# A change to a kernel

A Trainium2 kernel in Tile. Each change is traced through the code before it is run; then its result is given, and at the end why.

## The inputs

From the reference program:

~~~python
D_MODEL = 1024
BATCH = 1
SEQ = 256
DEPTH = 1
CTX_LEN = 256
GRID_W = 64
GLA_HEADS = 4
GLA_DK = 128
GLA_DV = 256
GLA_RANK = 16
GLA_TAU = 16.0
GLA_CHUNK = 64
GLA_QK = GLA_HEADS * GLA_DK
GLA_V = GLA_HEADS * GLA_DV
RET_HEADS = 4
RET_DK = 128
RET_DV = 256
RET_CHUNK = 128
RET_QK = RET_HEADS * RET_DK
RET_V = RET_HEADS * RET_DV
ROPE_BASE = 10000.0
N_GROUPS = 4
EXPERTS_PER_GROUP = 8
N_EXPERTS = N_GROUPS * EXPERTS_PER_GROUP
TOP_K = 2
EXPERT_FF = 256
MOE_BLOCK = 128
NORM_EPS = 1e-6
IN_SPLITS = (GLA_QK, GLA_QK, GLA_V, GLA_V, GLA_RANK, GLA_RANK,
             RET_QK, RET_QK, RET_V, RET_V, D_MODEL, D_MODEL)
IN_WIDTH = sum(IN_SPLITS)
HEAD_DIM = 64
ROPE_THETA = 10000.0
EPS = 1e-6
ATTN_SCALE = HEAD_DIM ** -0.5
Q_BLOCK = 128
DSA_HEADS = 8
DSA_Q_RANK = 256
DSA_KV_RANK = 128
IDX_HEADS = 8
IDX_DIM = 64
IDX_SCALE = IDX_HEADS ** -0.5 * IDX_DIM ** -0.5
DSA_TOPK_MAX = 256
NSA_HEADS = 8
NSA_KV_HEADS = 2
NSA_GROUP = NSA_HEADS // NSA_KV_HEADS
CMP_BLOCK = 32
def setup_inputs(seed=0):
    out = dict(first_inputs(seed))
    for name, value in second_inputs(seed + 1).items():
        if name != "x":
            out[name + "_2"] = value
    return out
def setup_inputs(seed=0):
    import zlib
    import numpy as np
    out = dict(_drawn_inputs(seed))
    spreads = {}
    factors = {'b_router_group': 8.0,
     'b_router_expert': 2.759,
     'norm1_g_2': 2.772,
     'dsa_cq_g_2': 3.261,
     'dsa_ckv_g_2': 8.0,
     'idx_k_ln_g_2': 3.867,
     'idx_k_ln_b_2': 4.706,
     'dsa_qn_g_2': 8.0,
     'dsa_kn_g_2': 8.0,
     'nsa_cmp_pe_2': 8.0,
     'nsa_qn_g_2': 8.0,
     'nsa_kn_g_2': 8.0,
     'norm2_g_2': 8.0,
     'mem_norm_g_2': 8.0,
     'xq_norm_g_2': 8.0,
     'xk_norm_g_2': 8.0,
     'norm3_g_2': 9.602}
    for name, (base, spread) in spreads.items():
        noise = np.random.default_rng([zlib.crc32(name.encode()), seed]).standard_normal(out[name].shape)
        drawn = base * np.exp(spread * noise) if base else spread * noise
        out[name] = __import__('jax').numpy.asarray(drawn.astype(out[name].dtype))
    for name, factor in factors.items():
        out[name] = (out[name] * factor).astype(out[name].dtype)
    return out
~~~

## The kernel

This version passes the check below. Parts that the changes do not touch are left out, as marked.

~~~python
import math
from contextlib import ExitStack, nullcontext
import numpy as np
import concourse.bass as bass
import concourse.tile as tile
from concourse import mybir
F32 = mybir.dt.float32
F32R = mybir.dt.float32r
U8 = mybir.dt.uint8
I32 = mybir.dt.int32
AF = mybir.ActivationFunctionType
ALU = mybir.AluOpType
# ... lines 13 to 15 left out
T = 256
# ... lines 17 to 19 left out
FIXED = 8
# ... lines 21 to 29 left out
        self.at, self.parts, self.n = {}, [], 0
    def add(self, name, a):
        a = np.asarray(a, dtype=np.float32).reshape(128, -1)
        self.at[name] = (self.n, a.shape[1])
# ... lines 34 to 36 left out
        return np.ascontiguousarray(np.concatenate(self.parts, axis=1))
# ... lines 38 to 89 left out
    same = np.tile(np.eye(32, dtype=np.float32), (4, 4))
# ... lines 91 to 110 left out
    for nm in ('norm1', 'norm2', 'norm3'):
# ... lines 112 to 115 left out
    for nm in ('dsa_qn_g', 'nsa_qn_g'):
# ... lines 117 to 131 left out
    slot = np.zeros((128, 2, 2, 4))
# ... lines 133 to 204 left out
    at = {'smalls': pk.at, 'mconst': mk.at, 'const2': ck.at}
# ... lines 206 to 211 left out
class Kern:
    def __init__(self, tc, I, out, at, dump=None):
        self.tc, self.nc, self.I, self.out, self.at = tc, tc.nc, I, out, at
# ... lines 215 to 224 left out
        return (pool or self.ring).tile([128, 2048], F32, tag="w", name="wt")
    def load_w(self, name, *idx, pool=None):
        t = self.wtile(pool)
        src = self.I[name]
        for i in idx:
            src = src[i]
        self.nc.sync.dma_start(out=t, in_=src)
        return t
    def split(self, src, n=1024, into=None, after=(None, None), engine=None):
        nc = self.nc
        hi, lo = into or [self.hl.tile([128, n], F32R, tag=p, name=p) for p in ("hi", "lo")]
# ... lines 236 to 240 left out
    def w_step(self, k, parts, streams, outs, off=0):
        nc = self.nc
        hi, lo = parts[k // 4]
# ... lines 244 to 251 left out
    def x_step(self, k, parts, streams, outs):
        nc = self.nc
        hi, lo = parts[k // 4]
        c = slice(k % 4 * 256, k % 4 * 256 + 256)
        for (xh, xl), ps in zip(streams, outs):
# ... lines 257 to 262 left out
    def proj_w(self, name, i, streams, tag="ps", off=0, wt=None, parts=None, lows=(None, None)):
        wt = self.load_w(name, i) if wt is None else wt
        outs = [self.bank("pw", tag) for _ in streams]
        parts = parts or []
# ... lines 267 to 271 left out
    def proj_w2(self, name, idx, stream, tags, off=0):
        wts = [self.load_w(name, i) for i in idx]
        outs = [self.bank("pw", t) for t in tags]
        parts = [[], []]
# ... lines 276 to 281 left out
    def proj_x(self, name, i, streams, tag="ps", wt=None, parts=None, lows=(None, None)):
        wt = self.load_w(name, i) if wt is None else wt
        outs = [self.bank("px", tag) for _ in streams]
        parts = parts or []
        for k in range(8):
            if k // 4 == len(parts):
                parts.append(self.split(wt[:, k * 256:(k + 4) * 256], engine=lows[k // 4]))
            self.x_step(k, parts, streams, outs)
        return outs
# ... lines 291 to 296 left out
    def parts_chunk(self, src, c, gain, hi, lo, off=0, tag=None):
        nc = self.nc
        ps = self.bank("tp", tag or "tp")
# ... lines 300 to 303 left out
        for kk in range(2):
# ... lines 305 to 308 left out
            last = nc.scalar.mul(hi[:, d, :], p, g), nc.vector.scalar_tensor_tensor(lo[:, d, :], p, g, hi[:, d, :].bitcast(F32), op0=ALU.mult, op1=ALU.subtract)
# ... lines 310 to 323 left out
    def run(self, upto=3):
        tc, nc = self.tc, self.nc
        with ExitStack() as es:
# ... lines 327 to 329 left out
            self.ring = ent(tc.tile_pool(name="ring", bufs=3))
# ... lines 331 to 340 left out
            R = dict(side="right", reuse_waits="tile")
# ... lines 342 to 364 left out
                            with tc.tile_pool(name="b2", bufs=1, **R) as P:
# ... lines 366 to 379 left out
        ps = self.bank("ada", "tp")
# ... lines 381 to 427 left out
    def mixer(self, PA, PB, PC):
        tc, nc, I = self.tc, self.nc, self.I
# ... lines 430 to 448 left out
        wada, wt = [], [self.wtile() for _ in range(3)]
# ... lines 450 to 458 left out
        wlr, same = wlrs[:, 0:256].rearrange("p (k n) -> p k n", k=8), wlrs[:, 256:384]
# ... lines 460 to 463 left out
        def normed(r, src, tag, last=None):
# ... lines 465 to 472 left out
            for t in range(2):
                last = v.tensor_scalar(xn[:, t, :], src[:, t, :], rs[:, t:t + 1], None, op0=ALU.mult).ins
            hf = tb([128, 8, 256], tag, name="hf")
# ... lines 476 to 489 left out
        last = normed(1, cx, "M1")
# ... lines 491 to 503 left out
        parts = [[], [], []]
        outs = [[self.bank(("pw", "pw", "px")[i]) for _ in range(2)] for i in range(3)]
        def chunk(c, after=None):
# ... lines 507 to 514 left out
            for r in range(2):
                hf = xT[r]
                for k in (2 * c, 2 * c + 1):
                    if r and k % 2:
                        nc.scalar.activation(hf[:, k, :], hf[:, k, :], AF.Identity, scale=sA[:, k, r:r + 1], bias=ada[:, k, r:r + 1])
                    else:
                        (nc.gpsimd if r else v).tensor_scalar(hf[:, k, :], hf[:, k, :], sA[:, k, r:r + 1], ada[:, k, r:r + 1],
                                                              op0=ALU.mult, op1=ALU.add)
                a = nc.scalar.copy(S[r][0][:, s, :], hf[:, s, :]).ins
                b = v.tensor_tensor(S[r][1][:, s, :], hf[:, s, :], S[r][0][:, s, :].bitcast(F32), op=ALU.subtract).ins
            return a, b
        def part(i, hh, after=(None, None)):
            parts[i].append(self.split(wt[i][:, hh * 1024:(hh + 1) * 1024], into=places[2 * i + hh], after=after,
                                       engine=nc.gpsimd if (i, hh) == (1, 1) else None))
        def products(c, i):
            for k in (2 * c, 2 * c + 1):
                (self.x_step if i == 2 else self.w_step)(k, parts[i], [SC, SL], outs[i])
        part(0, 0)
        last = chunk(0, self.low)
        with tc.issue_after(last[0]):
            for evac in evacs:
                evac()
        part(1, 0, last)
        products(0, 0)
        last = chunk(1)
        products(0, 1)
        products(1, 0)
        part(2, 0, last)
        part(0, 1, last)
        last = chunk(2)
# ... lines 545 to 547 left out
        part(1, 1, last)
# ... lines 549 to 556 left out
        for kk in range(2):
            for j in range(4):
                k = kk * 4 + j
                for r, hf in ((0, lhf), (1, chf)):
                    nc.tensor.matmul(lr_ps[32 * j:32 * j + 32, r * 256:(r + 1) * 256], lhsT=wlr[:, k, :],
                                     rhs=hf[:, k, :], start=kk == 0 and r == 0, stop=kk == 1 and r == 1)
# ... lines 563 to 568 left out
        nc.gpsimd.tensor_tensor(lrwx[64:128], lrw[64:128], lrwx[64:128].bitcast(F32), op=ALU.subtract)
        nc.scalar.copy(lrx, lr_all)
        for a in (32, 96):
            v.tensor_tensor(lrx[a:a + 32], lr_all[a:a + 32], lrx[a:a + 32].bitcast(F32), op=ALU.subtract)
# ... lines 573 to 588 left out
        gate = nc.gpsimd.memset(xcc[:, :, 0:1], 0.0).ins
# ... lines 590 to 593 left out
        def vproj(base, names, tags, done=None):
# ... lines 595 to 597 left out
            for c in range(4):
                pc, pl = done if done and c == 0 else self.proj_x('w1', base + c, [SC, SL], lows=(None, None) if base == 4 else (PO, None))
                nc.scalar.copy(b[:, :, c * 256:(c + 1) * 256], pc.rearrange("p (t n) -> p t n", t=2))
                v.tensor_copy(a[:, :, c * 256:(c + 1) * 256], pl.rearrange("p (t n) -> p t n", t=2))
                yield
# ... lines 603 to 622 left out
        def sums(r):
            for i in range(8):
                v.tensor_tensor_scan(xx[r][:, i, 1:257], mn[r][:, i, :], xx[r][:, i, 1:257], 0.0, op0=ALU.add, op1=ALU.subtract)
        sums(0)
        self.dump("xcl", xcl[:, :, 0:257])
        for c in range(2):
            pl, = self.proj_w('w1', 2 + c, [SL])
            late = nc.scalar.mul(QK[:, 2 * c:2 * c + 2, 0, :], pl.rearrange("p (h t) -> p h t", h=2), 128.0 ** -0.5).ins
        def gla_states():
# ... lines 632 to 634 left out
            for d in range(2):
# ... lines 636 to 647 left out
                yield
# ... lines 649 to 651 left out
            yield
        def gla_levels():
            STs, SXs, qxs = [], [], []
            for hp in range(2):
# ... lines 656 to 660 left out
                for li, w in enumerate([128] + LEVELS + [0]):
                    if w:
# ... lines 663 to 672 left out
                        sub(Ev[:, :, 0, :, w:], xFs[:, :, :, w:], mF, op=ALU.subtract)
                        sub(Ev[:, :, 0, :, :w], mB, xB0[:, :, :, :w], op=ALU.subtract)
                        sub(Ev[:, :, 1, :, :w], mF, xFs[:, :, :, :w], op=ALU.subtract)
                        sub(Ev[:, :, 1, :, w:], xB0[:, :, :, w:], mB, op=ALU.subtract)
# ... lines 677 to 694 left out
                    yield
# ... lines 696 to 698 left out
        def gla_out():
# ... lines 700 to 702 left out
            for hp in range(2):
# ... lines 704 to 708 left out
                for h in range(2):
                    v.tensor_scalar(qx[:, 1, h, :], xB[:, h, 0:256], xB[:, h, 256:257], None, op0=ALU.subtract)
# ... lines 711 to 713 left out
                for i in range(2):
# ... lines 715 to 729 left out
                    yield
            self.dump("og", og)
            st['rg'] = self.rstd(ssg.rearrange("p a b -> p (a b)"), 8, 1.0 / 256, "rsg")
        def ret():
# ... lines 734 to 746 left out
            yield
# ... lines 748 to 750 left out
            yield
            rQ, rK, rvl = st['rQ'], st['rK'], st['rvl']
            for u in (rK, rQ):
# ... lines 754 to 761 left out
                yield
# ... lines 763 to 767 left out
            for j in range(2):
# ... lines 769 to 775 left out
                yield
            orr = st['orr'] = ta([128, 2, D], "O8", name="orr")
            mv = st['mv'] = self.small.tile([128, 4, 2, 2], F32, tag="mv", name="mv", bufs=1)
            for c in range(2):
                for i in range(2):
# ... lines 781 to 796 left out
                    yield
# ... lines 798 to 800 left out
        with tc.issue_after(gate):
            nc.gpsimd.dma_start(out=self.crow, in_=I['crow'].to_broadcast([128, D]))
        for k in range(2):
            tr = tb([128, 512], "t2", name="ctr", bufs=2)
            cr = self.crow[:, k * 512:(k + 1) * 512]
            with tc.issue_after(late):
# ... lines 807 to 809 left out
        def both():
            yield from self.ada_steps(1)
            yield from self.ada_steps(2)
# ... lines 813 to 823 left out
        for c in range(2):
            pc, pl = self.proj_w('w1', 8 + c, [SC, SL])
            nc.scalar.mul(rK[:, 2 * c:2 * c + 2, :], pl.rearrange("p (h t) -> p h t", h=2), 128.0 ** -0.5)
# ... lines 827 to 829 left out
            nc.scalar.mul(rkc[:, 2 * c:2 * c + 2, :], pc.rearrange("p (h t) -> p h t", h=2), 128.0 ** -0.5)
# ... lines 831 to 843 left out
        bg = ret()
        def gates(which, base, gain, hi, lo):
# ... lines 846 to 850 left out
            for c in range(4):
                pl, = self.proj_x('w1', base + c, [SL], lows=(None, PO) if which == 'g' else (PO, None))
                pv = pl.rearrange("p (t n) -> p t n", t=2)
                pull(bg, 2 if which == "g" else 3)
# ... lines 855 to 858 left out
                yield c, sg, gn
        hi, lo = (tb([128, 8, 256], "h1" + n, F32R, name="oTg") for n in "hl")
        og = st['og']
        for c, sg, gn in gates("g", 16, None, hi, lo):
# ... lines 863 to 865 left out
            if c:
                self.parts_chunk(og, c - 1, gn, hi, lo)
        self.og_parts = (hi, lo)
        sgs = []
        srg = ta([128, 2, D], "B8", name="srg")
        for c, sg, _ in gates("r", 20, None, None, None):
            if c == 0:
                self.parts_chunk(og, 3, gn, hi, lo)
            nc.gpsimd.tensor_copy(srg[:, :, c * 256:(c + 1) * 256], sg)
        pull(bg, 99)
        hi, lo = (tb([128, 8, 256], "R" + n, F32R, name="oTr") for n in "12")
        orr, mv, rr = st['orr'], st['mv'], st['rr']
        def gated(c):
            cs = slice(c * 256, (c + 1) * 256)
            for i in range(2):
                v.tensor_scalar(orr[:, i, cs], orr[:, i, cs], mv[:, c, i, 0:1], rr[:, 2 * c + i:2 * c + i + 1], op0=ALU.subtract, op1=ALU.mult)
            v.tensor_tensor(orr[:, :, cs], orr[:, :, cs], srg[:, :, cs], op=ALU.mult)
        self.or_parts = (hi, lo)
        self.ths = []
        for which in range(2):
            th = tb([128, 8, 256], "M%d" % which, name="th")
            for c in range(4):
                pl, = self.proj_w('w1', 24 + 4 * which + c, [SL])
                nc.scalar.activation(th[:, 2 * c:2 * c + 2, :], pl.rearrange("p (b t) -> p b t", b=2), AF.Tanh, scale=0.5)
                if which == 0:
                    gated(c)
                    if c:
                        self.parts_chunk(orr, c - 1, 0.5, hi, lo)
                elif c == 0:
                    self.parts_chunk(orr, 3, 0.5, hi, lo)
# ... lines 896 to 909 left out
    def merge(self, PB, PC):
        nc, I, v, ada = self.nc, self.I, self.nc.vector, self.ada
# ... lines 912 to 921 left out
        self.early = [next(self.loads) for _ in range(2)]
# ... lines 923 to 925 left out
        for c in range(4):
# ... lines 927 to 935 left out
            v.tensor_tensor(yl[:, s, :], y, yh[:, s, :].bitcast(F32), op=ALU.subtract)
# ... lines 937 to 940 left out
        self.held = self.tc.alloc_tile_pool(name="held", bufs=1, reuse_waits="tile")
# ... lines 942 to 950 left out
        w2 = [self.load_w('w2', 8), self.load_w('w2', 9)]
        more(2)
        for c in range(4):
            po, = self.proj_x('w2', 8 + c, [(yh, yl)], wt=w2[c])
            last = self.last
            if c < 2:
                w2.append(self.load_w('w2', 10 + c))
# ... lines 958 to 964 left out
            if c > 1:
                with self.tc.issue_after(last):
# ... lines 967 to 969 left out
        with self.tc.issue_after(last):
# ... lines 971 to 976 left out
    def expert_loads(self):
        order = [('memT',), ('wxkv', 0)]
# ... lines 979 to 993 left out
        for i, o in enumerate(order):
            n = i % 15
            pool = self.ring2 if n < 8 else self.ring3 if n < 12 else self.ring
            if i < 2:
                yield self.load_w(*o, pool=pool)
# ... lines 999 to 1006 left out
            yield t
    def router_logits(self, hf):
# ... lines 1009 to 1021 left out
        def turned(c):
            self.sumsq_chunk(h, c, ss, also=c == 3)
            for kk in range(2):
# ... lines 1025 to 1028 left out
                if kk:
                    self.last_turn = v.tensor_scalar(hf[:, k, :], ps[:, 0:256], A2[:, k:k + 1], None, op0=ALU.mult).ins
                else:
                    nc.scalar.mul(hf[:, k, :], ps[:, 0:256], A2[:, k:k + 1])
        def logits(c):
            if c == 0:
                self.rt = self.bank("rt")
            for k in (2 * c, 2 * c + 1):
                for t in range(2):
                    self.last_logit = nc.tensor.matmul(self.rt[:, t * 64:t * 64 + 36], lhsT=hf[:, k, t * 128:(t + 1) * 128],
                                                       rhs=wr[:, k, :], start=k == 0 and t == 0, stop=k == 7 and t == 1).ins
        return turned, logits
    def memory_keys(self, hf, wt, tag):
# ... lines 1042 to 1049 stand in the diff
        ss = S.tile([128, 2, 4], F32, tag="ssm", name="ssm", bufs=1)
# ... lines 1051 to 1060 stand in the diff
        r2 = S.tile([128, 2], F32, tag="rsm2", name="rsm2", bufs=1)
        v.tensor_tensor(r2, r, r, op=ALU.mult)
        def post(ps):
            sq = tiles("sq", F32)
            nc.scalar.activation(sq, ps, AF.Square)
# ... lines 1066 to 1068 left out
            km = tiles("sq", F32)
            for t in range(2):
                for h in range(2):
                    cs = slice(t * 256 + h * 128, t * 256 + h * 128 + 128)
                    nc.scalar.mul(km[:, cs], ps[:, cs], f[:, t, h:h + 1])
            return km
        def turned(c, km):
# ... lines 1076 to 1079 left out
            nc.scalar.mul(self.xkT[:, 2 * c:2 * c + 2, :], pt.rearrange("p (h m) -> p h m", h=2), self.sm('xk_norm'))
        km = post(self.k0)
        yield
        pull(self.memory_keys(hf, self.load_w('wxkv', 1), "bg"), 99)
        turned(0, km)
        km = post(self.keys)
# ... lines 1086 to 1101 stand in the diff
    def onehot(self, P, pos, i64, g):
        OH = P.tile([128, 2, 256], F32R, name="OH", tag="OH")
        equal = self.nc.vector.tensor_tensor
        for t in range(2):
            if 4 * g < FIXED:
                b = [128, 4, 64]
                ins = equal(OH[:, t].rearrange("p (e s) -> p e s", e=4), pos[:, t, 4 * g:4 * g + 4].unsqueeze(2).to_broadcast(b),
# ... lines 1109 to 1115 left out
            for j in (1, 2):
                b = [128, 2, 32]
                ins = equal(o[:, :, 32 + 32 * j:64 + 32 * j], q[:, :, j:j + 1].to_broadcast(b), i64[:, None, 0:32].to_broadcast(b), op=ALU.is_equal)
        return OH, ins.ins
    def moe(self, P):
        tc, nc, I, ada, h = self.tc, self.nc, self.I, self.ada, self.h
        S, v = self.small, nc.vector
        self.ahead += [next(self.loads) for _ in range(3)]
        for i, (tag, bufs) in enumerate((("aux", 1), ("XT", 2))):
            self.ahead.insert(4 + i, P.tile([128, 2 * D], F32, name="w0", tag=tag, bufs=bufs))
            nc.sync.dma_start(out=self.ahead[4 + i], in_=I['wgu'][2 + i, 0])
        def tiles(n):
            self.ahead += [next(self.loads) for _ in range(n - len(self.ahead))]
            r, self.ahead = self.ahead[:n], self.ahead[n:]
            return r
        mr, mcol, A2, B2 = self.mr, self.mcol, self.A2, self.B2
        i64, keyrow, rankrow = mr[:, 36:100], mr[:, 100:132], mr[:, 132:164]
        def st(name, *shape):
            return S.tile([128] + list(shape), F32, tag=name, name=name, bufs=1)
# ... lines 1135 to 1141 stand in the diff
        tri, ones = (P.tile([128, 128], F32R, name=n, tag="hid", bufs=2) for n in ("tri", "ones"))
        nc.scalar.copy(tri, mcol('tri'))
        nc.scalar.copy(ones, self.ones)
        with tc.issue_after(self.last_turn):
# ... lines 1146 to 1168 left out
        chosen = v.tensor_scalar(A, Lr, -3.2e38, None, op0=ALU.is_lt).ins
        xh = P.tile([128, 2, D], F32R, name="xh", tag="xh")
        xl = P.tile([128, 2, D], F32R, name="xl", tag="xl")
        def low(c):
            cs = slice(c * 256, (c + 1) * 256)
            for t in range(2):
                v.scalar_tensor_tensor(xl[:, t, cs], h[:, t, cs], rs[:, t:t + 1], xh[:, t, cs].bitcast(F32), op0=ALU.mult, op1=ALU.subtract)
        for c in range(4):
            cs = slice(c * 256, (c + 1) * 256)
            for t in range(2):
                nc.scalar.mul(xh[:, t, cs], h[:, t, cs], rs[:, t:t + 1])
        with tc.issue_after(chosen):
            low(0)
        with tc.issue_after(self.last_logit):
            pull(keys, 9)
        ps = self.bank("pos", "tp")
        for t in range(2):
            nc.tensor.matmul(ps[:, t * 32:(t + 1) * 32], lhsT=tri, rhs=A[:, t, :], start=True, stop=t == 0)
        placed = nc.tensor.matmul(ps[:, 32:64], lhsT=ones, rhs=A[:, 0, :], start=False, stop=True).ins
# ... lines 1188 to 1190 left out
        with tc.issue_after(placed):
            pull(keys, 99)
        nc.scalar.copy(self.k0, self.keys)
        OHs = {0: self.onehot(P, pos, i64, 0)}
        with tc.issue_after(OHs[0][1]):
# ... lines 1196 to 1198 left out
        with tc.issue_after(chosen):
            v.tensor_tensor(ge, L[:, :, 0:4], gm.to_broadcast([128, 2, 4]), op=ALU.subtract)
# ... lines 1201 to 1206 left out
        v.tensor_tensor(ex, m2, m1, op=ALU.subtract)
# ... lines 1208 to 1223 left out
        def order():
# ... lines 1225 to 1256 left out
            v.tensor_tensor(Wr[:, :, 1, :], Wp, Wr[:, :, 0, :].bitcast(F32), op=ALU.subtract)
            v.tensor_tensor(cnt, cnt, cap, op=ALU.subtract)
# ... lines 1259 to 1268 left out
        def gather(g):
# ... lines 1270 to 1273 left out
            mask = smask[more].rearrange("p a (h e) -> p a h e", h=2)
            XT = P.tile([128, 8, 256], F32, name="XT", tag="XT", bufs=2)
            res = G[g] = [XT]
            for k2 in range(4):
# ... lines 1278 to 1291 left out
                if k2 % 2:
                    yield
# ... lines 1294 to 1307 left out
            v.tensor_tensor(wm.rearrange("p a (h e) -> p a h e", h=2), wv, mask, op=ALU.mult)
# ... lines 1309 to 1311 left out
            yield
        def by_turns(steps):
            last = None
            for step in steps:
                with tc.issue_after(last) if last else nullcontext():
                    last = step().ins
            return last
# ... lines 1319 to 1329 left out
        def experts(n, pr, XT, before):
            pg = self.bank("gu")
            gu(pg, pr, XT, 0, tiles(n))
            before = turn(before)
            gu(pg, pr, XT, 1, tiles(n))
# ... lines 1335 to 1342 left out
        def down(n, pr, hT, ws, yh, yl):
            wts = tiles(n)
# ... lines 1345 to 1349 left out
            for nh in range(2):
# ... lines 1351 to 1354 left out
                v.tensor_tensor(yl[:, pr, c], y, yh[:, pr, c].bitcast(F32), op=ALU.subtract)
# ... lines 1356 to 1370 left out
        wts = [tiles(2) for _ in range(3)]
# ... lines 1372 to 1374 left out
        with tc.issue_after(first):
# ... lines 1376 to 1382 left out
        last = FIXED // 2 + (32 - FIXED) // 3
        many = [2] * (FIXED // 2) + [3] * ((32 - FIXED) // 3)
        for p in range(1, last + 1):
            g, pr = divmod(p, 2)
            if p == 1:
                gu(pgs[1], 1, cur[0], 1, tiles(2))
                hT = turn(pend[0])
                hid = gated(pgs[1])
            elif p < last:
# ... lines 1392 to 1396 left out
            def ahead():
                if p < last - 1 and pr:
# ... lines 1399 to 1414 left out
        tc, nc, I, v, h = self.tc, self.nc, self.I, self.nc.vector, self.h
# ... lines 1416 to 1459 left out
    def fold(self, ss, m, n, s, s2, post, tag, later=False):
# ... lines 1461 to 1465 left out
        def last():
# ... lines 1467 to 1469 left out
        return last if later else last()
    def proj_o(self, wt, hi, lo, banks, start, stop):
        nc = self.nc
        for half in range(2):
            whi, wlo = self.split(wt[:, half * 1024:(half + 1) * 1024])
            for kk in range(2):
                k = 2 * half + kk
                w = slice(kk * 512, (kk + 1) * 512)
                for t in range(2):
                    s = slice(t * 128, (t + 1) * 128)
                    nc.tensor.matmul(banks[t], lhsT=hi[:, k, s], rhs=whi[:, w], start=start and k == 0, stop=False)
                    nc.tensor.matmul(banks[t], lhsT=hi[:, k, s], rhs=wlo[:, w], start=False, stop=False)
                    nc.tensor.matmul(banks[t], lhsT=lo[:, k, s], rhs=whi[:, w], start=False, stop=stop and k == 3)
    def second(self, P):
        nc, I, v, S, x = self.nc, self.I, self.nc.vector, self.small, self.h
        def til(shape, tag, dt=F32, name=None, bufs=1):
            return P.tile(shape, dt, tag=tag, name=name or tag, bufs=bufs)
        w3 = [self.load_w('w3', 0)]
        nfin = til([128, D], "nfin")
        nc.sync.dma_start(out=nfin, in_=I['nfin'].to_broadcast([128, D]))
        w3.append(self.load_w('w3', 1))
# ... lines 1491 to 1496 left out
        w3.append(self.load_w('w3', 2))
        wt = self.load_w('wq2')
# ... lines 1499 to 1503 left out
        hi, lo = self.fh, self.fl
        w30 = [self.split(w3[0][:, 0:1024], engine=nc.gpsimd)]
        lasts = []
        for c in range(4):
            last = self.parts_chunk(x, c, gain, hi, lo, tag=("tp", "bg")[c // 2])
            lasts.append(last)
# ... lines 1510 to 1515 left out
        with self.tc.issue_after(last[1]):
            for t in range(2):
                v.tensor_tensor(u[:, t], x[:, t], nfin, op=ALU.mult)
        with self.tc.issue_after(last[0]):
            for i, src in enumerate((x, u)):
                for t in range(2):
                    j = til([128, D], "q8", name="junk")
# ... lines 1523 to 1531 left out
        pcq, = self.proj_w('w3', 0, [(hi, lo)], wt=w3[0], parts=w30)
        ch, cl = til([128, 2, 256], "ch", F32R), til([128, 2, 256], "cl", F32R)
        for k in range(2):
            g = self.sm('cq_g')[:, k:k + 1]
            p = pcq[:, k * 256:(k + 1) * 256]
            nc.scalar.mul(ch[:, k], p, g)
            v.scalar_tensor_tensor(cl[:, k], p, g, ch[:, k].bitcast(F32), op0=ALU.mult, op1=ALU.subtract)
        sq = til(sq512, "s5", name="sq", bufs=5)
        nc.scalar.activation(sq, pcq, AF.Square)
        pm, = self.proj_x('w3', 1, [(hi, lo)], wt=w3[1], parts=w31)
        ps = self.bank("cqs", "bg")
# ... lines 1543 to 1546 left out
        scq = self.fold(ps[:, 0:2].unsqueeze(2), 1, 256, r12, q12, 1.0, "scq")
        scq = scq.rearrange("p t m -> p (t m)")
        ms = til([128, 2, 256], "ms")
        nc.scalar.copy(ms, pm.rearrange("p (t n) -> p t n", t=2))
        ckv, kix, wix, gns = ms[:, :, 0:128], ms[:, :, 128:192], ms[:, :, 192:200], ms[:, :, 200:224]
# ... lines 1552 to 1558 stand in the diff
        def qproj(w, tag):
            banks = [self.bank("pq", tag) for _ in range(2)]
            for c in range(4):
                o = banks[c // 2][:, (c % 2) * 256:(c % 2) * 256 + 256]
                s = slice(w * 512 + c * 128, w * 512 + c * 128 + 128)
# ... lines 1564 to 1569 left out
        def rope_T(ps, b, dst, cs, sn, tag):
            raw = til(sq512, "s5", name="raw", bufs=5)
            nc.scalar.copy(raw, ps)
            pr = self.bank("rot", "tp")
            nc.tensor.matmul(pr, lhsT=cc('perm'), rhs=raw, start=True, stop=True)
# ... lines 1575 to 1588 left out
        def kT(src, nm, tag):
            d = til([128, 256], "K" + nm)
# ... lines 1591 to 1595 left out
        def knorm(kv, n, nm):
# ... lines 1597 to 1602 left out
            rotate(kr, kv, (tabs[nm][:, 0], tabs[nm][:, 1]), [2, n, 64], "swk2")
# ... lines 1604 to 1607 left out
        def queries(banks, nm, s, s2):
            qT = til([128, 4, 256], "T" + nm)
            sps = self.bank("qss", "bg")
            for b in range(2):
                rope_T(banks[b], b, qT, tabs[nm][:, 0], tabs[nm][:, 1], "bg")
# ... lines 1613 to 1619 left out
            f = self.fold(sps[:, 0:16].rearrange("p (t m) -> p t m", t=2), 8, 64, s, s2, 0.125, "f" + nm, later=True)
            def factors():
                g = f()
                fp = S.tile([128, 2, 8], F32, tag="fp" + nm, name="fp", bufs=1)
# ... lines 1624 to 1626 left out
            return qT, factors
        pc, = self.proj_w('w3', 2, [(hi, lo)], wt=w3[2])
        wparts = [self.split(wt[:, k * 1024:(k + 1) * 1024]) for k in range(2)]
        rrow = til([128, 256], "s5", name="rrow", bufs=5)
        self.bcast_cols(r12, rrow, tag="bg")
        pqi = qproj(1, "ps")
        pt = self.bank("ckT", "bg")
# ... lines 1634 to 1636 left out
        nc.scalar.mul(cT, pt[:, 0:256], self.sm('ckv_g'))
# ... lines 1638 to 1658 left out
        qiT = til([128, 4, 256], "Tqi")
# ... lines 1660 to 1662 left out
        for t in range(2):
            v.tensor_scalar(kn[:, t, 0], kix[:, t], mv[:, t, 0:1], rk[:, t], op0=ALU.subtract, op1=ALU.mult)
# ... lines 1665 to 1674 left out
        for i, nm in enumerate(('kd', 'ks', 'kw')):
            tb = til([128, 2, 2, 64], "tab" + nm)
            for o in range(2):
                gr = row[:, i * 128 + o * 64:i * 128 + o * 64 + 64]
                with self.tc.issue_after(self.pow):
                    nc.gpsimd.tensor_tensor(tb[:, o], rope[:, o], gr[:, None, :].to_broadcast([128, 2, 64]), op=ALU.mult)
            tabs[nm] = tb
        tbc = til([128, 2, 64], "tabkc")
        with self.tc.issue_after(self.pow):
            nc.gpsimd.tensor_tensor(tbc, cc('ropec').rearrange("p (o d) -> p o d", o=2), row[:, 384:512].rearrange("p (o d) -> p o d", o=2), op=ALU.mult)
        for nm in ('dsa_qn_g', 'nsa_qn_g'):
            tb = til([128, 2, 256], "tab" + nm)
            for o, src in enumerate(('cosT', 'sinT')):
                nc.scalar.mul(tb[:, o], cc(src), self.sm(nm)[:, o:o + 1])
            tabs[nm] = tb
        pqd = qproj(0, "ps")
        pk = self.bank("kvd", "bg")
# ... lines 1692 to 1694 left out
        for t in range(2):
            nc.scalar.mul(kv[:, t].rearrange("p o d -> p (o d)"), pk[:, t * 128:(t + 1) * 128], skv[:, t])
# ... lines 1697 to 1700 left out
        qdT, fd = queries(pqd, 'dsa_qn_g', scq, s2c)
        kiT = kT(ki2, "ki", "ps")
        wcmp = til([128, 32, 64], "pT", name="wcmp", bufs=2)
# ... lines 1704 to 1707 left out
        Xl = til([128, 32, 2, 16], "q8", name="Xl")
# ... lines 1709 to 1713 left out
        pc = self.bank("cmp", "bg")
# ... lines 1715 to 1723 left out
        def full(i, nm):
            pb, = self.proj_x('w3', 3 + i, [(hi, lo)])
            kv2 = til([128, 2, 2, 2, 64], "kv" + nm)
            for t in range(2):
                nc.scalar.mul(kv2[:, t].rearrange("p o g d -> p (o g d)"), pb[:, t * 256:(t + 1) * 256], r12[:, t:t + 1])
            kvs.append([knorm(kv2[:, :, 0], 2, nm), kv2])
        kdT = kT(kd2, 'kd', "bg")
        full(0, 'ks')
        mem_steps(1)
# ... lines 1733 to 1735 left out
        dmask = {}
        for t in (1, 0):
# ... lines 1738 to 1742 left out
            for c0 in range(0, 4, nh):
                banks = [self.bank("ix") for _ in range(2)]
                for c in range(nh):
                    for j, ps in enumerate(banks):
                        with self.tc.issue_after(cmp_.ins):
                            nc.tensor.matmul(ps[:, c * n:(c + 1) * n], lhsT=qiT[64 * j:64 * j + 64, c0 + c, t * 128:(t + 1) * 128],
                                             rhs=kiT[64 * j:64 * j + 64, 0:n], start=True, stop=True)
                for j, ps in enumerate(banks):
                    rl = til(sq512, "s5", name="rl", bufs=5)
                    nc.scalar.activation(rl, ps, AF.Relu)
                    for c in range(nh):
                        h = 2 * (c0 + c) + j
# ... lines 1755 to 1761 left out
            big = til([128, n], "bg%d" % t, name="bg")
            with self.tc.issue_after(self.pow):
# ... lines 1764 to 1771 left out
            dm = dmask[t] = til([128, n], "dm%d" % t, F32R, name="dm")
            v.scalar_tensor_tensor(dm, ac, -1e30, cmask[:, m0], op0=ALU.add, op1=ALU.min)
        mem_steps(1)
        full(1, 'kw')
        kvs[0][0] = kT(kvs[0][0], 'ks', "bg")
# ... lines 1777 to 1787 left out
        mem_steps(1)
        pqn = []
        for c in range(2):
            p, = self.proj_w('w3', 5 + c, [(hi, lo)], tag="ps")
            pqn.append(p)
        kvs[1][0] = kT(kvs[1][0], 'kw', "bg")
        pt = self.bank("kbT", "bg")
# ... lines 1795 to 1797 left out
        pt = self.bank("vbd", "bg")
# ... lines 1799 to 1802 left out
        for t in range(2):
            nc.scalar.mul(x[:, t], u[:, t], r1[:, t:t + 1])
        self.dump("x2", x)
        cmr = til([128, 256], "cmr", F32R)
        nc.scalar.copy(cmr, cmask)
# ... lines 1808 to 1814 stand in the diff
            mx = S.tile([128, 8], F32, tag="mx", name="mx")
            sums = S.tile([128, 8], F32, tag="sums", name="sums")
            for c0 in range(0, 4, nh):
                banks = [self.bank("sc") for _ in range(2)]
                for ps in banks:
                    nc.tensor.matmul(ps.rearrange("p (c s) -> p c s", c=nh), lhsT=idr, rhs=mask[:, None, :].to_broadcast([128, nh, n]),
# ... lines 1821 to 1828 stand in the diff
                    v.scalar_tensor_tensor(mx[:, hs], mx[:, hs], -1.0, f[:, t, hs], op0=ALU.mult, op1=ALU.mult)
                    for c in range(nh):
                        h = 4 * j + c0 + c
                        nc.scalar.activation(sm[:, h], ps[:, c * n:(c + 1) * n], AF.Exp, scale=f[:, t, h:h + 1], bias=mx[:, h:h + 1],
                                             accum_out=sums[:, h:h + 1])
            v.tensor_scalar(sums, sums, 1e-30, None, op0=ALU.max)
            rc = S.tile([128, 8], F32, tag="rc", name="rc")
            v.reciprocal(rc, sums)
            if gate is not None:
                v.tensor_tensor(rc.rearrange("p (j c) -> p j c", j=2), rc.rearrange("p (j c) -> p j c", j=2),
                                gate.rearrange("p (c j) -> p j c", j=2), op=ALU.mult)
            return sm, rc, t
        def turn(sm, rc, t):
            pT = til([128, t + 1, 2, 512], "pT", name="pT", bufs=2)
            for j in range(2):
# ... lines 1844 to 1846 left out
                for s_ in range(t + 1):
                    ps = self.bank("pT", "tp")
                    for c in range(4):
                        nc.tensor.transpose(ps[:, c * 128:(c + 1) * 128], sm[:, 4 * j + c, s_ * 128:(s_ + 1) * 128], self.ident)
                    if j:
                        v.tensor_copy(pT[:, s_, j], ps)
                    else:
                        nc.scalar.copy(pT[:, s_, j], ps)
            return pT
        mh, ml = self.fh, self.fl
        def mix(po, c0, t):
            pv = po.rearrange("p (c q) -> p c q", c=4)
            s = (slice(None), slice(c0, c0 + 4), slice(t * 128, (t + 1) * 128))
            nc.scalar.copy(mh[s], pv)
            v.tensor_tensor(ml[s], pv, mh[s].bitcast(F32), op=ALU.subtract)
        nm4, n01 = cc('nmask').rearrange("p (t n) -> p t n", t=2), cc('n01').rearrange("p (t n) -> p t n", t=2)
        def compressed(t):
            ps = self.bank("cs", "bg")
# ... lines 1865 to 1873 left out
            v.tensor_tensor(pcm, pcm, mx.unsqueeze(2).to_broadcast(bc), op=ALU.subtract)
# ... lines 1875 to 1883 left out
            pt = self.bank("pcT", "bg")
# ... lines 1885 to 1889 left out
        def nsa(t, b):
            if not late:
                late.append(fn())
            sm = scores(qnT, kvs[b][0], t, cmr[:, 128 - 128 * t:256], late[0], gt[:, t, :, 1 + b])
            yield
            if b == 0:
                pcT = compressed(t)
            pT = turn(*sm)
            if b == 0:
                pos[t] = self.bank("on", "bg")
                for c in range(4):
                    nc.tensor.matmul(pos[t][:, c * 128:(c + 1) * 128], lhsT=vb[:, c, :], rhs=pcT, start=c == 0, stop=False)
            for s_ in range(t + 1):
                for j in range(2):
                    nc.tensor.matmul(pos[t][64 * j:64 * j + 64, :], lhsT=kvs[b][1][:, s_, 1, j, :], rhs=pT[:, s_, j],
                                     start=False, stop=b == 1 and s_ == t)
            if b == 1:
# ... lines 1907 to 1913 stand in the diff
            for s_ in range(t + 1):
                for j in range(2):
                    nc.tensor.matmul(po[64 * j:64 * j + 64, :], lhsT=vd[:, s_, :], rhs=pT[:, s_, j], start=s_ == 0, stop=s_ == t)
            mix(po, 0, t)
            yield
# ... lines 1919 to 1925 left out
        for nh in range(2):
            self.proj_o(self.load_w('wo2', 1, nh), mh[:, 0:4], ml[:, 0:4], acc[nh], True, False)
# ... lines 1928 to 1933 left out
            for c in (2 * nh, 2 * nh + 1):
                self.parts_chunk(x, c, gain, fh, fl, off)
                self.sumsq_chunk(x, c, ss)
        for nh in range(2):
# ... lines 1938 to 1944 stand in the diff
        xqT = til([128, 4, 256], "Tqi", name="xqT")
        sps = self.bank("xss", "bg")
        pns = self.proj_w2('wxq', (0, 1), (fh, fl), ("ps", "ps"))
        for c in range(2):
            pn = pns[c]
            nc.scalar.mul(xqT[:, 2 * c:2 * c + 2], pn.rearrange("p (h t) -> p h t", h=2), self.sm('xq_norm'))
            sq = til(sq512, "s5", name="sq", bufs=5)
            nc.scalar.activation(sq, pn, AF.Square)
            for hh in range(2):
                for t in range(2):
                    o = t * 4 + 2 * c + hh
                    nc.tensor.matmul(sps[:, o:o + 1], lhsT=sq[:, hh * 256 + t * 128:hh * 256 + t * 128 + 128], rhs=self.ones[:, 0:1],
                                     start=True, stop=True)
        fx = self.fold(sps[:, 0:8].rearrange("p (t m) -> p t m", t=2), 4, 128, rx, rx2, 128.0 ** -0.5, "fx")
        oh, ol = til([128, 4, 256], "Tdsa_qn_g", F32R, name="oh"), til([128, 4, 256], "Tnsa_qn_g", F32R, name="ol")
        def xscores(t):
            sm = til([128, 4, 256], "sm", name="xsm", bufs=2)
            mx = S.tile([128, 4], F32, tag="mx4", name="mx4")
            sums = S.tile([128, 4], F32, tag="sums4", name="sums4")
            for c in range(2):
                ps = self.bank("xs")
                for j in range(2):
                    h = 2 * c + j
                    nc.tensor.matmul(ps[:, j * 256:(j + 1) * 256], lhsT=xqT[:, h, t * 128:(t + 1) * 128], rhs=self.xkT[:, h, :],
                                     start=True, stop=True)
                hs = slice(2 * c, 2 * c + 2)
                v.tensor_reduce(mx[:, hs], ps.rearrange("p (j s) -> p j s", j=2), op=ALU.max, axis=AX.X)
                v.scalar_tensor_tensor(mx[:, hs], mx[:, hs], -1.0, fx[:, t, hs], op0=ALU.mult, op1=ALU.mult)
                for j in range(2):
                    h = 2 * c + j
# ... lines 1975 to 1983 stand in the diff
            for h in range(4):
                v.tensor_scalar(sm[:, h], sm[:, h], rc[:, h:h + 1], None, op0=ALU.mult)
            pT = til([128, 2, 512], "pT", name="xpT", bufs=2)
            for m in range(2):
# ... lines 1988 to 1990 left out
                (nc.scalar.copy if m else v.tensor_copy)(pT[:, m], ps)
            po = self.bank("xo", "bg")
            for h in range(4):
                for m in range(2):
                    nc.tensor.matmul(po[:, h * 128:(h + 1) * 128], lhsT=self.xv[:, m, h * 128:(h + 1) * 128],
                                     rhs=pT[:, m, h * 128:(h + 1) * 128], start=m == 0, stop=m == 1)
            pv, s = po.rearrange("p (h q) -> p h q", h=4), slice(t * 128, (t + 1) * 128)
            nc.scalar.copy(oh[:, :, s], pv)
            v.tensor_tensor(ol[:, :, s], pv, oh[:, :, s].bitcast(F32), op=ALU.subtract)
        self.s4 = S.tile([128, 2, 4], F32, tag="s4", name="s4", bufs=1)
        for nh in range(2):
            po = [self.bank("xo2") for _ in range(2)]
            self.proj_o(self.load_w('wxo', nh), oh, ol, po, True, True)
            add_rows(nh, po, self.sm('norm3'), self.s4, 0)
        self.dump("x4", x)
    def mlp(self, P):
        nc, I, v, x = self.nc, self.I, self.nc.vector, self.h
        def til(shape, tag, dt=F32, name=None, bufs=1):
            return P.tile(shape, dt, tag=tag, name=name or tag, bufs=bufs)
        acc = [[self.bank("acc") for _ in range(2)] for _ in range(2)]
        def first(c, pi=None):
# ... lines 2012 to 2020 left out
            v.tensor_tensor(rlo, rl, rh.bitcast(F32), op=ALU.subtract)
            return rh, rlo
        def second(c, rh, rlo):
            wt = self.load_w('wfo', c)
            for k in range(2):
                whi, wlo = self.split(wt[:, k * 1024:(k + 1) * 1024])
                for t in range(2):
                    s = slice(t * 128, (t + 1) * 128)
                    for nh in range(2):
                        w = slice(nh * 512, (nh + 1) * 512)
                        a = acc[t][nh]
                        last = c == 15 and k == 1
                        nc.tensor.matmul(a, lhsT=rh[:, k, s], rhs=whi[:, w], start=c == 0 and k == 0, stop=False)
                        nc.tensor.matmul(a, lhsT=rh[:, k, s], rhs=wlo[:, w], start=False, stop=False)
                        nc.tensor.matmul(a, lhsT=rlo[:, k, s], rhs=whi[:, w], start=False, stop=last)
        ahead = [first(c, p) for c, p in enumerate(self.proj_w2('wfi', (0, 1), (self.fh, self.fl), ("bg", "bg")))]
# ... lines 2037 to 2048 left out
def kernel(**inputs):
    import concourse.bacc as bacc
    from concourse.bass_utils import run_bass_kernel_spmd
    arrays, at = prepare(inputs)
# ... lines 2053 to 2059 left out
~~~

## The check

Each version is built for the chip and then run in the instruction-level simulator with its race detector on. The run must end, and the outputs must be finite and agree with the reference within bounds. A version can fail by a data race, a semaphore race, a deadlock, NaN or inf, wrong values, a read of memory that it has not written, or a refusal by the build. The simulator fills memory that was never written with NaN and refuses most reads of bytes that still belong to an earlier tile. Tile gives a tile its slot at its first write; tiles of one tag take their slots in the order in which the code first writes them, while other ready work may be reordered; a deadlock over slots is found when the kernel is built. The race detector takes semaphore waits and drains, with what follows from them, as order. Queue order serves between TensorE's matmuls and transposes, except in the row-tile case below; on another engine it does not order a compute instruction's write after an earlier compute instruction's read, whatever the distance. It also counts as data races, when nothing orders them, two engines on one PSUM bank and 32-partition quadrant, reads included; two matmuls from different row tiles of one tiling mode into one bank and quadrant; and two Pool instructions in which different Q7 cores both read or both write the same 16 partitions, the cores being counted from each operand's start partition. A wait on an engine's compute instruction covers its earlier compute instructions. Most reads of SBUF or PSUM bytes last written under another tensor's name are refused, padding included.

## Change 1, to the kernel above

~~~diff
--- before.py
+++ after.py
@@ -1042,8 +1042,8 @@
         ps = self.keys = self.bank("kvm", tag)
         for t in range(2):
             for k in range(8):
-                self.nc.tensor.matmul(ps[:, t * 256:(t + 1) * 256], lhsT=hf[:, k, t * 128:(t + 1) * 128],
-                                      rhs=wt[:, k * 256:(k + 1) * 256], start=k == 0, stop=k == 7)
+                self.kvm = self.nc.tensor.matmul(ps[:, t * 256:(t + 1) * 256], lhsT=hf[k // 4][:, k % 4, t * 128:(t + 1) * 128],
+                                                 rhs=wt[:, k * 256:(k + 1) * 256], start=k == 0, stop=k == 7).ins
                 yield
     def memory_kv(self, tiles):
         nc, I, S, v = self.nc, self.I, self.small, self.nc.vector
@@ -1051,10 +1051,10 @@
         mem = self.wtile().rearrange("p (t d) -> p t d", t=2)
         nc.sync.dma_start(out=mem, in_=I['mem'].rearrange("(t p) d -> p t d", p=128))
         raw, g = self.load_w('memT').rearrange("p (k t) -> p k t", k=8), self.sm('mem_norm')
-        hf = tiles("memT", F32)
+        hf = tiles("hf", F32)
         for c in range(4):
             for k in (2 * c, 2 * c + 1):
-                nc.scalar.mul(hf[:, k, :], raw[:, k, :], g[:, k:k + 1])
+                nc.scalar.mul(hf[k // 4][:, k % 4, :], raw[:, k, :], g[:, k:k + 1])
             self.sumsq_chunk(mem, c, ss)
         yield
         r = self.rstd_rows(ss, "rsm")
@@ -1086,16 +1086,11 @@
         yield
         turned(1, km)
         yield
-        raw = self.load_w('memT').rearrange("p (k t) -> p k t", k=8)
-        hi, lo = parts = tiles("memh", F32R), tiles("meml", F32R)
-        for k in range(8):
-            nc.scalar.mul(hi[:, k, :], raw[:, k, :], g[:, k:k + 1])
-            v.scalar_tensor_tensor(lo[:, k, :], raw[:, k, :], g[:, k:k + 1], hi[:, k, :].bitcast(F32), op0=ALU.mult, op1=ALU.subtract)
-        yield
         for c in range(2):
-            ps, = self.proj_x('wxkv', 2 + c, [parts], tag="bg")
-            for t in range(2):
-                nc.scalar.mul(self.xv[:, t, c * 256:(c + 1) * 256], ps[:, t * 256:(t + 1) * 256], r[:, t:t + 1])
+            yield from self.memory_keys(hf, self.load_w('wxkv', 2 + c), "bg")
+            ps = self.keys
+            nc.scalar.mul(self.xv[:, 0, c * 256:(c + 1) * 256], ps[:, 0:256], r[:, 0:1])
+            v.tensor_scalar(self.xv[:, 1, c * 256:(c + 1) * 256], ps[:, 256:512], r[:, 1:2], None, op0=ALU.mult)
             yield
         self.dump("xkT", self.xkT)
         self.dump("xv", self.xv)
@@ -1135,7 +1130,7 @@
         raw, g = self.early[0].rearrange("p (k t) -> p k t", k=8), self.sm('mem_norm')
         for k in range(8):
             nc.scalar.mul(raw[:, k, :], raw[:, k, :], g[:, k:k + 1])
-        keys = self.memory_keys(raw, self.early[1], "ps")
+        keys = self.memory_keys([raw[:, 0:4], raw[:, 4:8]], self.early[1], "ps")
         gtop, etop = st("gtop", 2, 8), st("etop", 2, 8)
         for a in (gtop, etop):
             v.memset(a, 3.0e38)
@@ -1552,7 +1547,7 @@
         self.xv = til([128, 2, 512], "xv")
         self.xkT = til([128, 4, 256], "xkT")
         mkv = self.memory_kv(lambda nm, dt: til([128, 512], "s5", dt, name=nm, bufs=5) if nm == "sq" else
-                             til([128, 8, 256], "pT", dt, name=nm, bufs=2))
+                             [til([128, 4, 256], tag, dt, name=nm) for tag in ("q8", "Tqi")])
         def mem_steps(n):
             for _ in range(n):
                 next(mkv, 0)
@@ -1808,7 +1803,7 @@
         mem_steps(1)
         fd = fd()
         late = []
-        def scores(qT, kT_, t, mask, f, gate):
+        def scores(qT, kT_, t, mask, f, gate, between=0):
             n = 128 * (t + 1)
             nh = 512 // n
             sm = til([128, 8, n], "sm", name="sm", bufs=2)
@@ -1821,8 +1816,10 @@
                                      start=True, stop=False)
                 for c in range(nh):
                     for j, ps in enumerate(banks):
-                        nc.tensor.matmul(ps[:, c * n:(c + 1) * n], lhsT=qT[64 * j:64 * j + 64, c0 + c, t * 128:(t + 1) * 128],
-                                         rhs=kT_[64 * j:64 * j + 64, 0:n], start=False, stop=c == nh - 1)
+                        last = nc.tensor.matmul(ps[:, c * n:(c + 1) * n], lhsT=qT[64 * j:64 * j + 64, c0 + c, t * 128:(t + 1) * 128],
+                                                rhs=kT_[64 * j:64 * j + 64, 0:n], start=False, stop=c == nh - 1).ins
+                with self.tc.issue_after(last):
+                    mem_steps(between)
                 for j, ps in enumerate(banks):
                     hs = slice(4 * j + c0, 4 * j + c0 + nh)
                     v.tensor_reduce(mx[:, hs], ps.rearrange("p (c s) -> p c s", c=nh), op=ALU.max, axis=AX.X)
@@ -1907,7 +1904,7 @@
                 mix(pos[t], 4, t)
             yield
         def dsa(t):
-            sm = scores(qdT, kdT, t, dmask[t], fd, None)
+            sm = scores(qdT, kdT, t, dmask[t], fd, None, 6 if t else 5)
             yield
             pT = turn(*sm)
             po = self.bank("od", "bg")
@@ -1938,7 +1935,6 @@
             self.proj_o(self.load_w('wo2', 0, nh), mh[:, 4:8], ml[:, 4:8], acc[nh], False, True)
             add_rows(nh, acc[nh], self.sm('norm2'), s3, 0)
         self.dump("x3", x)
-        mem_steps(1)
         rx = self.rstd_rows(s3, "rx")
         rx2 = S.tile([128, 2], F32, tag="rx2", name="rx2", bufs=1)
         v.tensor_tensor(rx2, rx, rx, op=ALU.mult)
@@ -1975,9 +1971,8 @@
                     nc.scalar.activation(sm[:, h], ps[:, j * 256:(j + 1) * 256], AF.Exp, scale=fx[:, t, h:h + 1],
                                          bias=mx[:, h:h + 1], accum_out=sums[:, h:h + 1])
             return sm, sums
-        mem_steps(1)
         parts = [xscores(t) for t in range(2)]
-        mem_steps(1)
+        mem_steps(99)
         for t, (sm, sums) in enumerate(parts):
             rc = S.tile([128, 4], F32, tag="rc4", name="rc4")
             v.reciprocal(rc, sums)
~~~

### Trace

1. Hunks in order.
 - `memory_keys`: the stationary operand becomes `hf[k // 4][:, k % 4, ...]`, and the handle is kept in `self.kvm`. It touches the `kvm` bank.
 - `memory_kv` head: `hf` becomes a pair of tiles, named "hf".
 - `memory_kv` tail: the second `memT` load, the tiles `memh`/`meml` (tag `pT`) and `proj_x` go. Two `memory_keys` runs on `wxkv` 2 and 3 replace them, and the evacuation is split over Scalar and Vector.
 - `moe`: passes `[raw[:, 0:4], raw[:, 4:8]]`.
 - `second`: the pair is `[128, 4, 256]` F32 in tags `q8` and `Tqi`, one slot each.
 - `scores`: takes `between`, and calls `mem_steps(between)` behind `last`.
 - `dsa`: passes 6 or 5.
 - Three single `mem_steps(1)` calls go; one `mem_steps(99)` follows `xscores`.

2. Are the indices right? For k = 0, `hf[0][:, 0]`; k = 3, `hf[0][:, 3]`; k = 4, `hf[1][:, 0]`; k = 7, `hf[1][:, 3]`. The writer uses the same split: `nc.scalar.mul(hf[k // 4][:, k % 4, :], raw[:, k, :], g[:, k:k + 1])`. All eight chunks are written before any product. In `moe`, `raw[:, 4:8]` at k = 4 gives row 4 of `raw`, as before. The weight slice is `wt[:, k * 256:(k + 1) * 256]`, a contraction of 128 partitions by 256 columns; `proj_x` also cut `wt` into 256-wide chunks by k, and its result was read as `ps[:, t * 256:(t + 1) * 256]`. The layout of the value product therefore agrees.

3. Does precision or type change? Operands are F32 on both sides, the form already used for the keys. The removed form was a three-term F32R split. The new product has no coarser operand, and nothing mixes F32 with F32R.

4. Does `start=k == 0` at t = 1 spoil t = 0? The Trainium skill's PSUM page says that a first matmul clears the bits of the whole 2 KiB bank on its quadrants, but not the data. By then t = 0 has finished k = 7, so no later addition to it exists. Columns 256 to 511 overwrite at k = 0 and then accumulate. The two groups are consecutive in the generator, even when its steps are spread out, and all write one bank in queue order.

5. Step counts. The printed generator has four steps through `turned(1, km)`. The printed calls before the `scores` function are after `full(0, 'ks')`, after the mask loop, after `full(1, 'kw')`, and just before `fd = fd()`: four. Each value half then has 16 yields in `memory_keys` plus one after the evacuation: 17. `dsa(1)`: n = 256, nh = 2, c0 = 0 and 2, so 2 × 6 = 12. `dsa(0)`: n = 128, nh = 4, one trip, 5. The total of 17 covers half 0. `mem_steps(99)` takes half 1, and `next(mkv, 0)` tolerates exhaustion. With a different number of hidden calls, 99 would still drain the generator before `self.xv` is read. For `nsa`, `between=0` makes an empty loop.

6. Is `self.keys` the right bank at evacuation? It is set when the generator makes its bank, and no other `memory_keys` runs in this phase. `ps = self.keys` is taken straight after the sixteenth matmul, before another half opens.

7. Two engines now read one bank: Scalar takes `ps[:, 0:256]` and Vector takes `ps[:, 256:512]`. The PSUM page calls that a collision even for two reads at disjoint columns. Nothing in the kernel orders the pair explicitly. Tile, however, tracks dependencies by bank and serializes any same-bank pair of two engines within a tensor, and `ps` is one tensor. The pair is thus ordered. The Vector operands are legal: one PSUM tensor, an F32 `r[:, 1:2]` from SBUF, and an SBUF output.

8. `Tqi`, first handover. `hf` is first written in step one, after `full(0, 'ks')`, while `qiT` is still read by the mask loop's `lhsT=qiT[...]`. Could this lock? The write to `hf[1]` must wait for the last `ix` matmul. That matmul needs `kiT`, `cmp_` and `ix` banks, which the Relu frees. None of the printed mask work reads `hf`. The ring holds `mem` and `memT`; `memT` stays until `hf` is written, and the printed mask loop loads nothing through the ring. `qiT` is released, then `hf` is filled. The slot wait is legal, since other ready Scalar work may be scheduled ahead.

9. `q8`, first handover. `junk` and `Xl` are earlier in code; `Xl` feeds the compression work before step one. Their sizes are 1024 floats, equal to `[128, 4, 256]`. Whether a left-out line uses `q8` later cannot be read. The printed code has no later one.

10. `Tqi`, second handover, the tightest place. `xqT = til([128, 4, 256], "Tqi", ...)` is written before half 1's reads of `hf[1]`, which are traced only in `mem_steps(99)`. So `xqT`'s first write waits for matmuls coming later in code. Do those wait on `xqT`? They need `hf`, `wxkv` 3 in the ring, and a `bg` bank. The ring's predecessors are the `wxq` loads, freed by splits whose products go to `ps` banks. Ahead in `bg` is `xss`: its matmuls read `sq`, made by `nc.scalar.activation(sq, pn, AF.Square)`, not `xqT`; its reader is `fold`. The `pns` banks stay until `xqT` is written, but half 1 uses another tag. No `issue_after` surrounds `mem_steps(99)`. Half 1 can run first, `hf` releases, then `xqT` and the scores proceed. No cycle appears.

11. The `bg` bank held through `dsa`. The `kvm` bank of half 0 stays from `dsa(1)`'s scores to `dsa(0)`'s. `od`, `cs`, `pcT` and `on` want `bg` too. The bank counts and the order of the turns are left out. If two slots exist, one remains even if that bank is still held; `cs`, `pcT` and `on` use it in succession, while `on` is released by the second `nsa` turn, which needs `pT` and `tp` rather than another `bg` bank. The printed lines close no cycle, though this rests partly on the unseen order.

12. Does `issue_after(last)` create a cycle? `last` is the final score matmul of the trip. It reads `qT` and `kT_` and writes a `ps` bank, none produced by the memory steps. The edge touches PE instructions only, so loads and evacuations stay free.

13. Removed blocks. `memh`/`meml` leave `pT`, whose remaining tiles are still as large as 2048 floats. The second `memT` load goes because `hf` persists. `xv` is fully written, both halves, before `lhsT=self.xv[:, m, ...]`; Tile orders that read. `xkT` is complete at step four, before `xscores`.

14. Weighing. No value, bounds or ordering fault was found. The riskiest access is `xqT` in `hf`'s slot, closed by `ps` and `bg` being separate tags and by `sps` reading `sq`. The residue is a slot deadlock from the unseen turn order or a hidden user of `q8`. The forecast is a pass, with deadlock as the main alternative.

Verdict before the run: it passes the check (chance of passing: 75 in 100).

### Result

The version deadlocked.

~~~text
DeadlockException: Deadlock detected!
Tile xqT_8825 (needed by I-8945, InstActivation from kernel.py::1946) is waiting for a slot of tag 'Tqi' of pool 'b2' (bufs=1); all of that tag's slots are held by hf_7655.
Tile hi_9168 (needed by I-9170, InstTensorCopy from kernel.py::237) is waiting for a slot of tag 'hi' (without tag= or offset=, a tile's tag is its name) of pool 'hl2' (bufs=3); all of that tag's slots are held by hi_9088, hi_9104, hi_9152.
Tile wt_9222 (needed by I-9223, InstDMACopy from kernel.py::231) is waiting for a slot of tag 'w' of pool 'ring' (bufs=3); all of that tag's slots are held by wt_9002, wt_9150, wt_9220.
If the tiles on a line above must be live at the same time, raise bufs= for their tag or give some of them another tag.
  line 2051, in kernel: with tile.TileContext(nc) as tc:
~~~

## Trying a fix

Step 10 named the right handover but wrongly found no cycle. `xqT_8825` waits for the one slot of `Tqi`, held by `hf_7655`; that tile is released only after the value matmuls of `wxkv` 3, traced later in `mem_steps(99)`. Their `kvm` bank follows `xss` in tag `bg`. The `xss` matmuls read `sq`, whose Activation reads the bank `pn` after the waiting write of `xqT`; likely Tile keeps those two accesses of one bank in order, so `xss` and then `kvm` stay unwritten. The lines for `hi_9168` and `wt_9222` are likely the projections queued behind, `wt_9002` being the unread `wxkv` 3. The set-off is placing `hf` in `Tqi`. One repair is to free `xqT` of `hf`. Tag `pT` has two large enough slots, whose earlier users need nothing from `xqT`; it costs no space.

~~~diff
--- before.py
+++ after.py
@@ -1939,5 +1939,5 @@
         rx2 = S.tile([128, 2], F32, tag="rx2", name="rx2", bufs=1)
         v.tensor_tensor(rx2, rx, rx, op=ALU.mult)
-        xqT = til([128, 4, 256], "Tqi", name="xqT")
+        xqT = til([128, 4, 256], "pT", name="xqT", bufs=2)
         sps = self.bank("xss", "bg")
         pns = self.proj_w2('wxq', (0, 1), (fh, fl), ("ps", "ps"))
~~~

`xqT` now waits only for an attention `pT` whose products come earlier, so `sq`, `xss` and the second value half can proceed. The new handover is the second `xpT`, which may wait for `xqT`; its last reads are the score matmuls of `xscores(1)`, and those need neither `xpT`. Each slot already holds 2048 floats against 1024 needed, so space does not grow. A hidden fault in the later value product or an unseen tile remains possible, but a pass is likelier. Chance of passing: 85 in 100.

The patched version passed the check.

The run confirms that taking `xqT` out of `hf`'s slot ends the deadlock; the patched version was not run on a chip. It does not prove the link through `pn` and `sq`, which stays likely. The patch cures the fault and keeps the whole change. It gives up one of the two `pT` slots while `xqT` lives. Calling `mem_steps(99)` before `xqT` would also put the last reads of `hf` ahead of the handover; that was not tried.

## Why change 1 failed

A one-slot tag is passed on in code order of first writes, by the check's text, so the earlier owner's last readers must be able to run while the next owner's first write is blocked. Before the change `Tqi` went from `qiT` straight to `xqT`, with every printed read of `qiT` written earlier, and the memory tiles lived in `pT`.

On a chip. The build stops while the instructions are being ordered, so no program exists and nothing reaches a chip.

The trace in hindsight. Step 10 found the exact place, that "`xqT`'s first write waits for matmuls coming later in code", then closed it with "Half 1 can run first". That assumed the scheduler would pass the slot-blocked `nc.scalar.mul(xqT...)` and issue the following `nc.scalar.activation(sq, pn, AF.Square)`. "May be reordered" is a permission, not a promise. `sps` reading `sq` instead of `xqT` was no sure closure: both are made by Scalar instructions that read the same bank `pn`, and `xss` stands before half 1's bank in `bg`.

The printed order `xqT`, `xss`, `xscores`, `mem_steps(99)` with `bufs=1` showed the inversion. Step 8's handover from `qiT` to `hf` has the same shape, since the mask loop that reads `qiT` is written after step one, and it went through: the message shows `hf` in the slot. The order thus shows the risk, not the outcome. Step 14 repeated the closure and put the remaining risk down to "unseen turn order or a hidden user of `q8`", which the message does not bear out.

The counts in step 5 hold, and step 7's split evacuation stands unchanged in the patched version.

To carry over. When a change puts a tile into a one-slot tag, or lengthens a tile's life there, check that the last reader of each owner is written before the next owner's first write. With more slots, ask the same of the owner whose slot the new tile needs. If it is not, do not count on the scheduler running the later readers past the blocked write and whatever is ordered behind it.
